# A change to a kernel

A Trainium2 kernel in raw Bass. Each change is traced through the code before it is run; then its result is given, and at the end why.

## The inputs

From the reference program:

~~~python
D_MODEL = 1024
BATCH = 1
SEQ = 512
DEPTH = 1
LRU_WIDTH = D_MODEL * 5 // 4
LRU_HEADS = 10
LRU_HEAD_DIM = LRU_WIDTH // LRU_HEADS
LRU_C = 8.0
LRU_CONV = 4
POOL_WIDTH = D_MODEL
POOL_WINDOWS = (2, 4, 8, 16)
POOL_GROUPS = len(POOL_WINDOWS)
POOL_GROUP_DIM = POOL_WIDTH // POOL_GROUPS
N_BRANCHES = 2
IN_WIDTH = LRU_WIDTH + POOL_WIDTH + N_BRANCHES * D_MODEL
D_FF = D_MODEL * 11 // 4
FFN_CONV = 3
RMS_EPS = 1e-6
SSM_WIDTH = 512
SSM_GROUP = 16
SSM_GROUPS = SSM_WIDTH // SSM_GROUP
SSM_STATE = 64
ATT_HEADS = 8
ATT_HEAD_DIM = 64
ATT_WIDTH = ATT_HEADS * ATT_HEAD_DIM
KV_LATENT = 128
IDX_HEADS = 4
IDX_HEAD_DIM = 64
TOPK_MAX = 256
Q_BLOCK = 128
FFN_HIDDEN = ((-(-8 * D_MODEL // 3) + 255) // 256) * 256
IN_SIZES = (SSM_WIDTH, ATT_WIDTH, KV_LATENT, IDX_HEADS * IDX_HEAD_DIM, IDX_HEAD_DIM, IDX_HEADS, D_MODEL, D_MODEL)
D_IN = sum(IN_SIZES)
EPS = 1e-6
_drawn_inputs = setup_inputs
def setup_inputs(seed=0):
    out = dict(first_inputs(seed))
    for name, value in second_inputs(seed + 1).items():
        if name != "x":
            out[name + "_2"] = value
    return out
def setup_inputs(seed=0):
    import zlib
    import numpy as np
    out = dict(_drawn_inputs(seed))
    spreads = {}
    factors = {'b_gate': 8.0,
     'ba_f': 8.0,
     'bx_f': 8.0,
     'ba_b': 8.0,
     'bx_b': 8.0,
     'b_pool': 8.0,
     'conv_f_b': 7.528,
     'b_mod_2': 5.779,
     'norm1_g_2': 8.0,
     'ssm_a_re_2': 64.0,
     'ssm_a_im_2': 64.0,
     'ssm_log_dt_2': 64.0,
     'ssm_b_re_2': 64.0,
     'ssm_b_im_2': 64.0,
     'ssm_c_re_2': 64.0,
     'ssm_c_im_2': 64.0,
     'b_ssm_glu_2': 46.898,
     'kv_norm_g_2': 8.0,
     'idx_k_norm_g_2': 8.0,
     'norm2_g_2': 3.892}
    for name, (base, spread) in spreads.items():
        noise = np.random.default_rng([zlib.crc32(name.encode()), seed]).standard_normal(out[name].shape)
        drawn = base * np.exp(spread * noise) if base else spread * noise
        out[name] = jnp.asarray(drawn.astype(out[name].dtype))
    for name, factor in factors.items():
        out[name] = (out[name] * factor).astype(out[name].dtype)
    return out
~~~

## The kernel

This version passes the check below. Parts that the changes do not touch are left out, as marked.

~~~python
from contextlib import ExitStack
import numpy as np
import concourse.bass as bass
from concourse import mybir
F32 = mybir.dt.float32
F32R = mybir.dt.float32r
ALU = mybir.AluOpType
ACT = mybir.ActivationFunctionType
S = 512
UB = 8
NRAW = 4
NHI = 4
NLO = 4
NBLK = 1976
NUNIT = NBLK // UB
# ... lines 16 to 67 left out
NMB, NMC = 5, 10
# ... lines 69 to 78 left out
        self.events, self.gone, self.home, self.before, self.real = {}, {}, {}, {}, False
# ... lines 80 to 88 left out
    def at(self, *name):
        return self.events[name] if self.real else self.events.get(name, (None, 0))
    def freed(self, *name):
        most = {}
        for b in self.before[name]:
            for sem, n in self.gone[b] if self.real else self.gone.get(b, ()):
                if n > most.get(id(sem), (sem, 0))[1]:
                    most[id(sem)] = (sem, n)
        return list(most.values())
class Sig:
    def __init__(self, book, sem, by=1):
        self.book, self.sem, self.by, self.n = book, sem, by, 0
    def tick(self, name=None, *freed):
        self.n += self.by
        if name:
            self.book.note(name, (self.sem, self.n))
        self.release(*freed)
        return self.sem, self.by
    def note(self, *name):
        self.book.note(name, (self.sem, self.n))
    def release(self, *freed):
        for f in freed:
            self.book.free(f, (self.sem, self.n))
# ... lines 112 to 115 left out
        self.eng, self.seen = eng, {}
    def wait_ge(self, *events):
        for sem, value in events:
            if value > self.seen.get(id(sem), 0):
                self.seen[id(sem)] = value
                self.eng.wait_ge(sem, value)
# ... lines 122 to 127 left out
class Units:
# ... lines 129 to 137 left out
    def ahead(self, b=None):
        last = min((self.blocks if b is None else b) // UB + self.depth, NUNIT)
        out = list(range(self.next, last))
        self.next = max(self.next, last)
        return out
class Kit:
    def __init__(self, nc, top, x_d, w_d, mod_d, cond_d, vec_d, cst_d, inv_d, ssm_d, uk_d, spill_d,
# ... lines 145 to 148 left out
        self.cond_d, self.xs_d = cond_d, xs_d
        self.ssm_d, self.uk_d, self.spill_d, self.tab_d, self.out_d = (
            ssm_d, uk_d, spill_d, tab_d, out_d)
        self.plan = []
        self.book = book = Book()
        self.at, self.freed = book.at, book.freed
        def sig(name, by=1):
            s = Sig(book, top.enter_context(nc.semaphore(name)), by)
            self.sigs.append(s)
            return s
        self.sigs = []
        self.pe_done, self.act_done = sig("pe_done"), sig("act_done")
        self.dve_done, self.pool_done = sig("dve_done"), sig("pool_done")
        self.w_hi, self.w_neg = sig("w_hi"), sig("w_neg")
        self.w_lo = [sig(f"w_lo{i}", 16) for i in range(NLO)]
        self.raw_in = [sig(f"raw_in{i}", 16) for i in range(NRAW)]
        self.mod_in = [sig(f"mod_in{i}", 16) for i in range(NMB + NMC)]
        self.x_out = [sig(f"x_out{i}", 16) for i in range(8)]
        self.x_in = [sig(f"x_in{i}", 16) for i in range(8)]
        self.cond_in = sig("cond_in", 16)
# ... lines 169 to 174 stand in the diff
        self.y_out = [sig(f"y_out{i}", 16) for i in range(2)]
        def sb(name, shape, dt=F32):
            return top.enter_context(nc.sbuf_tensor(name, shape, dt))
        self.banks = [top.enter_context(nc.psum_tensor(f"ps{i}", [128, S], F32))[:, :]
                      for i in range(NBANK)]
        self.raw = sb("raw", [128, NRAW, UB * 128])
# ... lines 181 to 185 left out
        self.ident, self.ones, self.tri = (self.cst[:, i, :] for i in range(3))
# ... lines 187 to 190 left out
    def vc(self, name, j=0, n=1):
        return self.vec[:, VOFF[name] + j:VOFF[name] + j + n]
    def sm(self, name, j=0, n=1):
        return self.sml[:, SOFF[name] + j:SOFF[name] + j + n]
# ... lines 195 to 200 left out
    def sb(self, *name):
        return self.place(*self.book.home[name])[0]
    def sr(self, *name):
        return self.place(*self.book.home[name])[1]
    def ps(self, *name):
        return self.banks[self.bank[name]]
# ... lines 207 to 210 left out
def layout(k):
    home, before = k.book.home, k.book.before
# ... lines 213 to 216 left out
        before[name] = [o for o in dict.fromkeys(old) if o is not None]
    def take(*name):
        i, old = free.pop(0)
        put(name, i, 1, [old])
    def run(names, n, top=False):
        have = dict(free)
        i = next(i for i in sorted(have, reverse=top) if all(i + j in have for j in range(n)))
        free[:] = [f for f in free if not i <= f[0] < i + n]
        if len(names) == 1:
            put(names[0], i, n, [have[i + j] for j in range(n)])
        else:
            for j, name in enumerate(names):
                put(name, i + j, 1, [have[i + j]])
    def give(*name):
        i, n = home[name]
        free.extend((i + j, name) for j in range(n))
    def pair(*name):
        take(*name, "hi")
        take(*name, "lo")
    def give_pair(*name):
        give(*name, "hi")
        give(*name, "lo")
    def squares(n, m, keep=0):
        take("sq", n, m)
        if m != keep:
            give("sq", n, m)
    def rows(n):
        give("sq", n, 0)
    def normed(n, pairs):
        run([(pairs, m, h) for m in range(8) for h in ("hi", "lo")], 16)
        for m in range(8):
            take("nf", n, m)
            give("nf", n, m)
    for m in range(8):
        take("x0", m)
    run([("inv",)], 4)
# ... lines 253 to 255 left out
    normed(1, "h1")
# ... lines 257 to 302 left out
    for m in range(8):
        give_pair("h1", m)
    for m in range(8):
        squares(2, m)
    for m in range(8):
        give_pair("mg1", m)
    rows(2)
# ... lines 310 to 316 stand in the diff
            yield
        run([("trig",)], 2)
        take("tq")
        yield
        run([("tabw",)], 4, top=True)
# ... lines 322 to 347 left out
    for m in range(8):
        take("xw", m)
    for m in range(8):
# ... lines 351 to 353 left out
        if m == 4:
            for n in (0, 1):
# ... lines 356 to 377 stand in the diff
            take("q3", s)
            take("q4", s)
# ... lines 380 to 383 left out
            if s:
                outputs(s - 1)
# ... lines 386 to 392 stand in the diff
    def dsa():
        take("qi", 0)
# ... lines 395 to 458 left out
    def gates():
        for g in range(16):
            for _ in range(3):
                yield
            take("gate", g)
            give("gate", g)
            if g == 15:
                for m in range(8):
                    give_pair("u", m)
                run([("cond", 1)], 2, top=True)
                for i in range(7):
                    run([("mc", i)], 2, top=True)
            yield
    def glu():
        for m in range(8):
            take("sg", m)
            take("side", m)
            for _ in range(3):
                yield
            give("sg", m)
            yield
# ... lines 480 to 483 left out
    for j in range(4):
        give_pair("ys", j)
    take("sg", 8)
    take("sg", 9)
    for m in range(8):
# ... lines 489 to 494 stand in the diff
        give_pair("att", j)
    for m in range(8):
        squares(5, m)
    for m in range(8):
        give_pair("mg2", m)
    rows(5)
    normed(5, "h5")
# ... lines 502 to 517 left out
def tensor_engine(k, T):
    at, sb, sr, done = k.at, k.sb, k.sr, k.pe_done
# ... lines 520 to 524 left out
    def take(*tile):
        i, old = free.pop(0)
        k.bank[tile] = i
        k.book.before[tile] = [old] if old else []
        T.wait_ge(*k.freed(*tile))
        return k.banks[i]
    def give(*tile):
        free.append((k.bank[tile], tile))
# ... lines 533 to 548 left out
    def tile(w, m, ks, pair, norms=()):
# ... lines 550 to 649 left out
    done.release(*[("h2", i, h) for i in range(8) for h in ("hi", "lo")])
    def turn_b(c):
        b = take("s5_turn", c)
# ... lines 653 to 659 stand in the diff
        tile("w_down", m, range(22), "act1", [3, "g"] if m == 7 else ())
# ... lines 661 to 666 stand in the diff
    keep_warm(256)
    to_rows(3)
    keep_warm(480, 256)
# ... lines 670 to 698 stand in the diff
            yield
            if s:
# ... lines 701 to 707 stand in the diff
        tile("w_in_2", 10, range(8), "u")
        yield
# ... lines 710 to 712 left out
        T.wait_ge(at("kw"))
# ... lines 714 to 724 left out
        for t in (3, 2, 1):
            kmax = 128 * (t + 1)
            for hh in range(4):
                rows = slice(64 * (hh % 2), 64 * (hh % 2) + 64)
                b = take("rel_ps", t, hh)
                T.wait_ge(at("qi", hh // 2), at("ki"), at("ki_2"))
                matmul(b[:, 0:kmax], sb("qi", hh // 2)[rows, 128 * t:128 * t + 128],
                       sb("kw")[rows, 0:kmax], start=True, stop=True).then_inc(
                    *done.tick(("rel_ps", t, hh)))
                give("rel_ps", t, hh)
            for rnd in (2, 5, 8, 11, 14):
# ... lines 736 to 742 left out
                elif t == 3 and rnd == 8:
                    b = take("ck_turn")
                    T.wait_ge(at("ck"))
# ... lines 746 to 755 left out
        def latent(hh):
            rows = slice(64 * (hh % 2), 64 * (hh % 2) + 64)
# ... lines 758 to 777 left out
        for hh in range(8):
            rows = slice(64 * (hh % 2), 64 * (hh % 2) + 64)
# ... lines 780 to 810 left out
    def gates():
        for g in range(16):
            b = take("w_in_2", 12 + g)
            for i in range(8):
                block(("w_in_2", 12 + g), i, "u", b, i == 0, i == 7)
                if i in (1, 3, 5):
                    yield
            give("w_in_2", 12 + g)
            if g == 15:
                done.release(*[("u", i, h) for i in range(8) for h in ("hi", "lo")])
            yield
    def glu():
        for m in range(8):
            bs = [take("w_ssm_glu_2", 8 + m), take("w_ssm_glu_2", m)]
            for b, o in zip(bs, (8 + m, m)):
                for i in range(4):
                    block(("w_ssm_glu_2", o), i, "ys", b, i == 0, i == 3)
                    if i == 1:
                        yield
                give("w_ssm_glu_2", o)
                yield
# ... lines 832 to 859 left out
def scalar_engine(k, A):
    at, sb, sr, ps, freed, vc, sm, done = k.at, k.sb, k.sr, k.ps, k.freed, k.vc, k.sm, k.act_done
    act = A.eng.activation
    units = Units(NHI, NHI)
# ... lines 864 to 874 left out
    def weights(n):
        rounded_weights(units.due(n))
    def square(n, m, src, made, scale=1.0, last=False):
        if last:
            A.eng.preload_act_table(ACT.Sqrt)
        A.wait_ge(at(*made), *freed("sq", n, m))
        act(sb("sq", n, m), src, ACT.Square, scale=scale).then_inc(*done.tick(("sq", n, m)))
    def root(n, width):
        A.wait_ge(at("sums", n))
        act(sm("r", 4 * ROOTS.index(n), 4), ps("sums", n)[:, 0:4], ACT.Sqrt, bias=EPS,
            scale=1.0 / width).then_inc(*done.tick(("root", n), ("sums", n)))
    def rounded(pair, m, src, made):
        A.wait_ge(at(*made), *freed(pair, m, "hi"))
        act(sr(pair, m, "hi"), src, ACT.Copy).then_inc(*done.tick((pair, m, "hi")))
    def normed(n, pair, shift=None):
# ... lines 890 to 893 left out
                act(sr(pair, m, "hi"), sb("nf", n, m), ACT.Identity, bias=shift(m)).then_inc(
                    *done.tick((pair, m, "hi")))
            else:
                act(sr(pair, m, "hi"), sb("nf", n, m), ACT.Copy).then_inc(
                    *done.tick((pair, m, "hi")))
# ... lines 899 to 925 left out
    for kind, i in MIX:
# ... lines 927 to 935 left out
        elif kind == "lru_in":
# ... lines 937 to 939 left out
            act(sb("xa", i), ps("w_in", i), ACT.Identity, bias=vc("conv_a_b", i),
                scale=vc("conv_a_w", 20 + i)).then_inc(*done.tick(("xa_tap", i)))
        elif kind == "lru":
# ... lines 943 to 948 left out
            for d in range(2):
                A.wait_ge(at("rr", d, i), at("lam"), *freed("th", d, i))
                act(sb("th", d, i), sb("rr", d, i), ACT.Tanh,
                    scale=sm("half8", 10 * d + i)).then_inc(*done.tick(("th", d, i)))
            for d in range(2):
                A.wait_ge(at("th", d, i))
                act(sb("rr", d, i), sb("rr", d, i), ACT.Exp,
                    scale=sm("neg8", 10 * d + i)).then_inc(*done.tick(("decay", d, i)))
# ... lines 957 to 996 left out
    def up(j):
# ... lines 998 to 1000 left out
        act(sb("up", j), ps("w_up", j), ACT.Identity, bias=vc("conv_f_b", j),
            scale=vc("conv_f_w", 44 + j)).then_inc(*done.tick(("up_tap", j)))
# ... lines 1003 to 1011 left out
    for m in range(8):
        weights(22)
        square("g", m, sb("xw", m), ("x", 3, m), scale=vc("g_final", m), last=m == 7)
        if m < 7:
# ... lines 1016 to 1024 stand in the diff
    root(3, 1024)
    normed(3, "u", lambda m: sm("mod", m))
    for j in range(4):
# ... lines 1028 to 1033 stand in the diff
                j = s // 4
                A.wait_ge(at("s5_skip", j))
                act(sb("xs", j), sb("xs", j), ACT.Gelu_apprx_tanh).then_inc(
# ... lines 1037 to 1042 stand in the diff
            if s:
                outputs(s - 1)
                yield
        outputs(15)
        yield
    def proj(tile, w, scale=1.0, made=None):
        weights(8)
        A.wait_ge(at("w_in_2", w), *freed(*tile))
        act(sb(*tile), ps("w_in_2", w), ACT.Copy, scale=scale).then_inc(
            *done.tick(made or tile, ("w_in_2", w)))
    def dsa():
# ... lines 1054 to 1060 left out
        act(sm("wi", 0, 16).rearrange("p (t n) -> p t n", t=4),
            ps("kw_turn").rearrange("p (t n) -> p t n", t=4)[:, :, 64:68], ACT.Copy,
            scale=0.5).then_inc(*done.tick(("wi",), ("kw_turn",)))
# ... lines 1064 to 1069 left out
        A.eng.dma_start(sb("kw")[64:128], sb("kw")[0:64]).then_inc(*k.ki_in.tick(("ki_2",)))
# ... lines 1071 to 1110 left out
        for hh in range(8):
# ... lines 1112 to 1125 left out
            act(sb("o", hh), ps("o_ps", hh), ACT.Copy).then_inc(
# ... lines 1127 to 1130 left out
    def gates():
        for g in range(16):
            for _ in range(3):
                weights(2)
                yield
            weights(2)
            A.wait_ge(at("w_in_2", 12 + g), *freed("gate", g))
            act(sb("gate", g), ps("w_in_2", 12 + g), ACT.Sigmoid).then_inc(
                *done.tick(("gate", g), ("w_in_2", 12 + g)))
            A.wait_ge(at("gate", g))
            A.eng.dma_start(k.spill_d[g], sb("gate", g)).then_inc(
                *k.gate_io[g].tick(("gate_out", g), ("gate", g)))
            yield
    def glu():
        for m in range(8):
# ... lines 1146 to 1151 left out
            act(sb("side", m), ps("w_ssm_glu_2", 8 + m), ACT.Sigmoid,
                bias=vc("b_ssm_glu_2", 8 + m)).then_inc(
# ... lines 1154 to 1159 left out
    steps = {"d": dsa(), "s": s5(), "g": gates(), "u": glu()}
    for c in ORDER:
        next(steps[c], None)
    for m in range(8):
        weights(4)
# ... lines 1165 to 1171 stand in the diff
        if j > 1:
            weights(8)
# ... lines 1174 to 1176 left out
        if j > 1:
            weights(8)
# ... lines 1179 to 1195 stand in the diff
    scan, copy, memset = V.eng.tensor_tensor_scan, V.eng.tensor_copy, V.eng.memset
    reciprocal = V.eng.reciprocal
# ... lines 1198 to 1202 left out
    def square(n, m, x, made):
        V.wait_ge(at(*made), *freed("sq", n, m))
        tt(sb("sq", n, m), x, x, ALU.mult).then_inc(*done.tick(("sq", n, m)))
# ... lines 1206 to 1209 left out
    def rest(pair, m, src, *freed_by):
        V.wait_ge(at(pair, m, "hi"), *freed(pair, m, "lo"))
        tt(sr(pair, m, "lo"), src, sr(pair, m, "hi").bitcast(F32), ALU.subtract).then_inc(
            *done.tick((pair, m, "lo"), *freed_by))
    def halves(pair, m, src, *freed_by):
        V.wait_ge(done.now(), *freed(pair, m, "hi"))
        copy(sr(pair, m, "hi"), src).then_inc(*done.tick((pair, m, "hi")))
        rest(pair, m, src, *freed_by)
    def normed(n, pair, xname, made, gain, shift=None):
        for m in range(8):
            V.wait_ge(at("rows", n), at(*made, m), *freed("nf", n, m))
            stt(sb("nf", n, m), sb(xname, m), gain(m), ps("rows", n), ALU.mult,
                ALU.mult).then_inc(*done.tick(("nf", n, m), *([("rows", n)] if m == 7 else [])))
            if shift:
                V.wait_ge(at(pair, m, "hi"), *freed(pair, m, "lo"))
                stt(sr(pair, m, "lo"), sb("nf", n, m), shift(m), sr(pair, m, "hi").bitcast(F32),
                    ALU.add, ALU.subtract).then_inc(*done.tick((pair, m, "lo"), ("nf", n, m)))
            else:
                rest(pair, m, sb("nf", n, m), ("nf", n, m))
# ... lines 1229 to 1351 left out
    def constants():
# ... lines 1353 to 1421 left out
        q1, q2 = sb("tq")[:, 0:256], sb("tq")[:, 256:512]
# ... lines 1423 to 1461 left out
    def mod_step(n=1):
        nonlocal steps
        for u in range(steps, steps + n):
# ... lines 1465 to 1467 left out
            last = 19 <= u < 24 or u >= 38
# ... lines 1469 to 1498 left out
    def up(j):
        f, b = sb("up", j), ps("w_up", j)
        V.wait_ge(at("up_tap", j))
        stt(f[:, 1:S], b[:, 0:S - 1], vc("conv_f_w", j), f[:, 1:S], ALU.mult, ALU.add).then_inc(
# ... lines 1503 to 1511 left out
    for j in range(22):
# ... lines 1513 to 1518 left out
        if j == 11:
# ... lines 1520 to 1525 left out
            tt(sm("gs1", 0, 8), sm("gs1", 0, 8), vc("g_final", 0, 8), ALU.mult).then_inc(
# ... lines 1527 to 1529 left out
    glu_1(21)
    def s5_matrices():
# ... lines 1532 to 1538 stand in the diff
        tt(bre, bre, bc(cre, 32), ALU.mult).then_inc(*done.tick())
        tt(bim, bim, bc(cre, 32), ALU.mult).then_inc(*done.tick())
# ... lines 1541 to 1548 stand in the diff
            *done.tick(("x", 3, m), ("w_down", m)))
        add_square("g", m)
        if m == 7:
            square(3, 7, sb("xw", 7), ("x", 3, 7))
        add_square(3, m)
# ... lines 1554 to 1559 stand in the diff
    V.wait_ge(done.now())
    tt(r2, r2, b[:, 4:8], ALU.add).then_inc(*done.tick(("mean2",), ("sums", 3)))
# ... lines 1562 to 1565 left out
    normed(3, "u", "xw", ("x", 3), lambda m: sm("gs1", m), lambda m: sm("mod", m))
    for m in range(8):
# ... lines 1568 to 1573 stand in the diff
                j = s // 4
                V.wait_ge(at("s5_y", j), at("xs", j))
                stt(sb("xs", j), sb("xs", j), vc("ssm_d_2", j), ps("s5_y", j), ALU.mult,
                    ALU.add).then_inc(*done.tick(("s5_skip", j), ("s5_y", j)))
        for s in range(16):
            q1, q2, q3, q4 = (sb(f"q{i}", s) for i in (1, 2, 3, 4))
# ... lines 1580 to 1585 stand in the diff
            V.wait_ge(at("bu", 1, s), *freed("q2", s))
            tt(q2, im, tn, ALU.mult).then_inc(*done.tick(("turn_re", s)))
            V.wait_ge(*freed("q3", s))
            tt(q3, im, tc, ALU.mult).then_inc(*done.tick(None, ("bu", 1, s)))
            V.wait_ge(*freed("q4", s))
            tt(q4, re, tn, ALU.mult).then_inc(*done.tick(("turn_im", s), ("bu", 0, s)))
# ... lines 1592 to 1594 left out
            scan(q1, mag, q1, 0.0, ALU.mult, ALU.add).then_inc(*done.tick(("scan_re", s)))
            V.wait_ge(at("turned_im", s))
            scan(q3, mag, q3, 0.0, ALU.mult, ALU.add).then_inc(*done.tick(("scan_im", s)))
            V.wait_ge(at("scan_im", s))
            tt(q2, tn, q3, ALU.mult).then_inc(*done.tick())
            V.wait_ge(at("scan_re", s))
            tt(q4, tn, q1, ALU.mult).then_inc(*done.tick())
            tt(q1, tc, q1, ALU.mult).then_inc(*done.tick(("back_re", s)))
            tt(q3, tc, q3, ALU.mult).then_inc(
# ... lines 1604 to 1611 left out
    def dsa():
# ... lines 1613 to 1618 left out
        V.wait_ge(at("rows", "ki"), at("kw_turn"))
        stt(sb("kw")[0:64], sb("kw")[0:64], vc("idx_k_norm_g_2")[0:64], ps("rows", "ki")[0:64],
            ALU.mult, ALU.mult).then_inc(*done.tick(("ki",), ("rows", "ki")))
# ... lines 1622 to 1714 left out
    def glu():
        for m in range(8):
            yield
            yield
            yield
            V.wait_ge(at("glu_gate", m), at("w_ssm_glu_2", m))
            stt(sb("side", m), ps("w_ssm_glu_2", m), vc("b_ssm_glu_2", m), sb("side", m), ALU.add,
                ALU.mult).then_inc(*done.tick(("glu_out", m), ("w_ssm_glu_2", m)))
            if m > 3:
                mod_step()
            yield
# ... lines 1726 to 1729 left out
    for m in range(8):
# ... lines 1731 to 1733 left out
            *done.tick(None, ("w_attn_proj_2", m)))
        V.wait_ge(done.now(), at("side", m))
# ... lines 1736 to 1743 stand in the diff
    for m in range(8):
        gated_add(16, m, "w_out_2", 4, 5, 5)
        if m < 6:
            mod_step(2)
        if m == 6:
            mod_bias(24, 16)
            V.wait_ge(at("mod_cols", 24))
            stt(sm("gs2", 0, 8), sm("mod", 32, 8), 1.0, vc("norm2_g_2", 0, 8), ALU.add,
# ... lines 1752 to 1758 stand in the diff
            *done.tick(("f2", j), ("w_ffn_up_2", j)))
        rest("act2", j, sb("f2", j), ("f2", j))
# ... lines 1761 to 1765 left out
        gated_add(40, m, "w_ffn_down_2", 5, 6, 6)
# ... lines 1767 to 1773 stand in the diff
    tt = P.eng.tensor_tensor
    units = Units(NLO, 1)
    def halves(due):
        for u in due:
            P.wait_ge(at("w_neg", u))
            P.eng.dma_start(k.wlo[:, u % NLO, :].bitcast(F32), k.raw[:, u % NRAW, :],
                            accum_op=ALU.add).then_inc(*k.w_lo[u % NLO].tick(("w_lo", u)))
    def weights(n):
        halves(units.due(n))
    def normed():
        halves(units.ahead())
        weights(32)
    P.eng.dma_start(k.vec[:, :], k.vec_d).then_inc(*k.vec_in.tick(("vec",)))
    P.eng.dma_start(k.ident, k.cst_d[0]).then_inc(*k.ident_in.tick(("ident",)))
    P.eng.dma_start(k.tri, k.cst_d[1]).then_inc(*k.tri_in.tick(("tri",)))
    P.wait_ge(at("w_hi", 0))
    tt(k.wlo[:, 0, :], k.raw[:, 0, :], k.whi[:, 0, :].bitcast(F32), ALU.subtract).then_inc(
# ... lines 1791 to 1801 left out
    weights(70 + 8 + 10 + 64)
# ... lines 1803 to 1814 stand in the diff
                j = s // 4
# ... lines 1816 to 1823 stand in the diff
            P.wait_ge(at("turn_re", s))
            tt(q1, q1, q2, ALU.add).then_inc(*done.tick(("turned_re", s)))
            P.wait_ge(at("turn_im", s))
            tt(q3, q3, q4, ALU.subtract).then_inc(*done.tick(("turned_im", s)))
            yield
            P.wait_ge(at("back_re", s))
            tt(q1, q1, q2, ALU.subtract).then_inc(*done.tick(("z_re", s), ("q2", s)))
            P.wait_ge(at("back_im", s))
            tt(q3, q3, q4, ALU.add).then_inc(*done.tick(("z_im", s), ("q4", s)))
# ... lines 1833 to 1839 left out
    def dsa():
# ... lines 1841 to 1858 left out
    def gates():
        while True:
            weights(2)
            yield
    def glu():
        for m in range(8):
            for _ in range(3):
                weights(2)
                yield
            weights(2)
            P.wait_ge(at("glu_out", m), at("sg", m))
            tt(sb("side", m), sb("side", m), sb("sg", m), ALU.mult).then_inc(
                *done.tick(("side", m), ("sg", m)))
            yield
# ... lines 1873 to 1880 left out
    normed()
# ... lines 1882 to 1890 stand in the diff
        if u < NUNIT:
            if u >= NRAW:
                Q.wait_ge(at("w_lo", u - NRAW), at("w_hi", u - NRAW))
            dma(k.raw[:, u % NRAW, :], k.w_d[u]).then_inc(*k.raw_in[u % NRAW].tick(("raw", u)))
    def weights(n):
        for u in units.due(n):
            load(u + NRAW)
    def normed():
        for u in units.ahead():
            load(u + NRAW)
        weights(32)
    for m in range(4, 8):
        dma(sb("x0", m), k.x_d[m]).then_inc(*k.x_in[m].tick(("x0", m)))
# ... lines 1904 to 1907 left out
    dma(k.inv, k.inv_d).then_inc(*k.inv_in.tick(("inv",)))
# ... lines 1909 to 1919 left out
    def load_mod(n=1):
        nonlocal loads
        for u in range(loads, loads + n):
            last = u - (NMB if u < 24 else NMC)
            fresh = u < NMB or 24 <= u < 24 + NMC
            Q.wait_ge(*(freed(*mod_home(u)) if fresh else [at("mod_used", last)]))
            i = u % NMB if u < 24 else NMB + (u - 24) % NMC
            dma(sb(*mod_home(u)), k.mod_d[u]).then_inc(*k.mod_in[i].tick(("mod", u)))
        loads += n
    def store_table(s):
        Q.wait_ge(at("tab_made", s))
        dma(k.tab_d[s], sb("tabw")[:, 2 * S * (s % 2):2 * S * (s % 2 + 1)]).then_inc(
            *k.tab_out[s % 2].tick(("tab_out", s), *([("tabw",)] if s > 13 else [])))
    def load_cond(i):
        Q.wait_ge(*freed("cond", i))
        dma(sb("cond", i), k.cond_d).then_inc(*k.cond_in.tick(("cond_row", i)))
    def save_x(m):
        Q.wait_ge(at("x", 2, m))
        dma(k.xs_d[m], sb("x", m)).then_inc(*k.x_out[m].tick(("x_saved", m), ("x", m)))
    for m in range(8):
# ... lines 1940 to 1942 left out
        Q.wait_ge(*freed("x", m))
        dma(sb("x", m), k.x_d[m]).then_inc(*k.x_in[m].tick(("x", 1, m)))
# ... lines 1945 to 1962 left out
            store_table((j - 5) // 2)
# ... lines 1964 to 1980 stand in the diff
            yield
        for t in (3, 2, 1):
            for rnd in (2, 5, 8, 11, 14):
                if t == 3 and rnd == 2:
                    weights(8)
                if t == 3 and rnd == 5:
                    yield
                    yield
                yield
            weights(8)
            yield
        weights(8)
        while True:
            yield
    def gates():
        while True:
            weights(2)
            yield
    def load_gate(g):
        Q.wait_ge(at("gate_out", g), *freed("sg", g))
        dma(sb("sg", g), k.spill_d[g]).then_inc(*k.gate_io[g].tick(("sg", g)))
    def glu():
        for m in range(8):
            load_gate(m)
            for i in range(4):
                weights(2)
                if i == 3:
                    if m == 1:
# ... lines 2009 to 2015 stand in the diff
            left -= 1
        if c in parts and (c != "g" or left >= 0):
            next(parts[c], None)
    load_gate(8)
    load_gate(9)
# ... lines 2021 to 2026 stand in the diff
    for m in range(8):
# ... lines 2028 to 2030 left out
    normed()
# ... lines 2032 to 2035 left out
            load_mod()
# ... lines 2037 to 2055 stand in the diff
            k.book.real = real
            for s in k.sigs:
                s.n = 0
            def eng(e):
                return Eng(e if real else Counting())
            tensor_engine(k, eng(nc.tensor))
            scalar_engine(k, eng(nc.scalar))
# ... lines 2063 to 2066 left out
def lay_out(inputs, plan):
# ... lines 2068 to 2108 left out
        lo = np.clip(t - wd // 2, 0, S - 1)
        hi = np.clip(t + wd // 2 - 1, 0, S - 1)
        inv[:, g, :] = (1.0 / (hi - lo + 1)).astype(np.float32)
    ssm = np.zeros((128, 4, 16, 32), np.float32)
# ... lines 2113 to 2121 left out
    mod = one["w_mod_2"].T.reshape(48, 128, 1024)
# ... lines 2123 to 2130 left out
def program(nc):
# ... lines 2132 to 2135 left out
    xs = nc.dram_tensor("xs", (8, 128, S), F32, kind="Internal").ap()
# ... lines 2137 to 2146 left out
~~~

## The check

Each version is built for the chip and then run in the instruction-level simulator with its race detector on. The run must end, and the outputs must be finite and agree with the reference within bounds. A version can fail by a data race, a semaphore race, a deadlock, NaN or inf, wrong values, a read of memory that it has not written, or a refusal by the build. The simulator fills memory that was never written with NaN and refuses most reads of bytes that still belong to an earlier tile.

## Change 1, to the kernel above

~~~diff
--- before.py
+++ after.py
@@ -169,6 +169,8 @@
         self.vec_in, self.ident_in, self.tri_in, self.inv_in = (
             sig(n, 16) for n in ("vec_in", "ident_in", "tri_in", "inv_in"))
         self.ssm_in, self.uk_in, self.ki_in = (sig(n, 16) for n in ("ssm_in", "uk_in", "ki_in"))
+        self.wst_in = sig("wst_in", 16)
+        self.st_in = [sig(f"st_in{i}", 16) for i in range(8)]
         self.tab_out = [sig(f"tab_out{i}", 16) for i in range(2)]
         self.tab_in = [sig(f"tab_in{i}", 16) for i in range(3)]
         self.gate_io = [sig(f"gate_io{i}", 16) for i in range(16)]
@@ -310,7 +312,8 @@
     normed(2, "h2")
     for m in range(8):
         give("x", m)
-    run([("ssm",)], 6, top=True)
+    run([("ssm_b",)], 2, top=True)
+    run([("ssm_c",)], 2, top=True)
     run([("uk",)], 2, top=True)
     def constants():
         for _ in range(8):
@@ -356,22 +359,41 @@
                 take("sq5", n)
             for n in (0, 1):
                 give("sq5", n)
+        if m == 5:
+            for h in ("hi", "lo"):
+                run([("bt", h)], 2)
+            give("ssm_b")
     for j in range(22):
         give_pair("act1", j)
+    run([("wst",)], 8)
+    for h in ("hi", "lo"):
+        give("bt", h)
     give("sq", "g", 0)
     rows(3)
     normed(3, "u")
+    for m in range(8):
+        give("xw", m)
     for j in range(4):
         take("xs", j)
     run([("tbuf",)], 6)
+    def stacks(j):
+        pair("xq", j)
+        for s in range(4 * j, 4 * j + 4):
+            take("st", s)
+        give_pair("xq", j)
     def s5():
         def outputs(s):
-            give("q1", s)
-            give("q3", s)
+            for q in (s - 1, s) if s % 2 else ():
+                give("q1", q)
+                give("q3", q)
             if s % 4 == 3:
                 pair("ys", s // 4)
                 give("xs", s // 4)
+        stacks(0)
         for s in range(16):
+            if s % 4 == 2 and s < 14:
+                stacks(s // 4 + 1)
+            give("st", s)
             take("q1", s)
             take("q2", s)
             yield
@@ -386,7 +408,8 @@
                 yield
         outputs(15)
         yield
-        give("ssm")
+        give("ssm_c")
+        give("wst")
         give("tbuf")
         for i in range(7, NMC):
             run([("mc", i)], 2, top=True)
@@ -489,6 +512,7 @@
         if m < 6:
             take("sg", m + 10)
         give("sg", m + 8)
+        take("xz", m)
         pair("mg2", m)
         give("side", m)
     for j in range(4):
@@ -653,7 +677,8 @@
         T.wait_ge(at("s5_b"))
         for j in range(4):
             mm = transpose(b[:, 128 * j:128 * j + 128],
-                           k.ssm[:, c, 4 * j:4 * j + 4, :].rearrange("p s n -> p (s n)"), k.ident)
+                           k.ssm_b[:, c, 4 * j:4 * j + 4, :].rearrange("p s n -> p (s n)"),
+                           k.ident)
         mm.then_inc(*done.tick(("s5_turn", c)))
         give("s5_turn", c)
     for m in range(8):
@@ -661,6 +686,7 @@
         if m == 5:
             turn_b(0)
             turn_b(1)
+            done.release(("ssm_b",))
     done.release(*[("act1", i, h) for i in range(22) for h in ("hi", "lo")])
     keep_warm(480, 256)
     sums([3, "g"], 7)
@@ -670,29 +696,29 @@
     first(FIRST_IN_2, "u")
     to_rows("g")
     def s5():
-        def outputs(s):
-            j, i = divmod(s, 4)
-            rows = slice(32 * i, 32 * i + 32)
-            if i == 0:
+        def outputs(last):
+            if last % 2 == 0:
+                return
+            j, i = divmod(last, 4)
+            if i == 1:
                 take("s5_y", j)
             y = k.ps("s5_y", j)
-            T.wait_ge(at("z_re", s), at("z_im", s))
-            matmul(y[rows], k.ssm[:, 2, s, :], sb("q1", s), start=True, stop=False,
-                   tile_position=(0, 32 * i))
-            matmul(y[rows], k.ssm[:, 3, s, :], sb("q3", s), start=False, stop=True,
-                   tile_position=(0, 32 * i)).then_inc(
-                *done.tick(("s5_y_part", s), ("q1", s), ("q3", s)))
+            for c, z in ((0, "q1"), (1, "q3")):
+                for s in (last - 1, last):
+                    col = 32 * (s % 4)
+                    T.wait_ge(at("z_im" if c else "z_re", s))
+                    matmul(y[col:col + 32], k.ssm_c[:, c, s, :], sb(z, s), start=c == 0, stop=c == 1,
+                           tile_position=(0, col)).then_inc(*done.tick(None, (z, s)))
             if i == 3:
                 done.note("s5_y", j)
                 give("s5_y", j)
         for s in range(16):
             j, i = divmod(s, 4)
-            rows = slice(32 * i, 32 * i + 32)
             for c in range(2):
                 b = take("bu", c, s)
-                T.wait_ge(at("xs", j), at("s5_bt", 1))
-                matmul(b, k.bt[rows, c, j, :], sb("xs", j)[rows], start=True,
-                       stop=True).then_inc(*done.tick(("bu", c, s)))
+                T.wait_ge(at("wst"), at("st", s))
+                matmul(b, k.wst[0:96, i, c, j, :], sr("st", s)[0:96], start=True,
+                       stop=True).then_inc(*done.tick(("bu", c, s), *([("st", s)] if c else [])))
                 give("bu", c, s)
             yield
             yield
@@ -701,7 +727,7 @@
                 outputs(s - 1)
                 yield
         outputs(15)
-        done.release(("ssm",))
+        done.release(("ssm_c",), ("wst",))
         yield
     def dsa():
         tile("w_in_2", 9, range(8), "u")
@@ -1016,9 +1042,9 @@
             square(3, m, sb("xw", m), ("x", 3, m))
         if m == 5:
             for c in range(2):
-                A.wait_ge(at("s5_turn", c), *freed("ssm"))
-                act(k.bt[:, c].rearrange("p j n -> p (j n)"), ps("s5_turn", c),
-                    ACT.Copy).then_inc(*done.tick(("s5_bt", c), ("s5_turn", c)))
+                A.wait_ge(at("s5_turn", c), *freed("bt", "hi"))
+                act(sr("bt", "hi")[:, S * c:S * c + S], ps("s5_turn", c), ACT.Copy).then_inc(
+                    *done.tick(("bt_hi", c)))
     A.wait_ge(at("mean2"))
     act(sm("r2", 0, 4), sm("r2", 0, 4), ACT.Sqrt, bias=EPS * EPS, scale=1.0 / 1024).then_inc(
         *done.tick(("root2",)))
@@ -1028,6 +1054,8 @@
         A.wait_ge(at("w_in_2", j), *freed("xs", j))
         act(sb("xs", j), ps("w_in_2", j), ACT.Copy).then_inc(
             *done.tick(("xs", j), ("w_in_2", j)))
+        if j == 0:
+            rounded("xq", 0, sb("xs", 0), ("xs", 0))
     def s5():
         def outputs(s):
             if s % 4 == 3:
@@ -1037,6 +1065,8 @@
                     *done.tick(("s5_gelu", j)))
                 rounded("ys", j, sb("xs", j), ("s5_gelu", j))
         for s in range(16):
+            if s % 4 == 2 and s < 14:
+                rounded("xq", s // 4 + 1, sb("xs", s // 4 + 1), ("xs", s // 4 + 1))
             yield
             yield
             yield
@@ -1165,7 +1195,7 @@
         rounded("mg2", m, sb("side", m), ("merge2", m))
     for m in range(8):
         weights(8)
-        square(5, m, sb("xw", m), ("x", 5, m), last=m == 7)
+        square(5, m, sb("xz", m), ("x", 5, m), last=m == 7)
     root(5, 1024)
     normed(5, "h5", lambda m: sm("mod", 24 + m))
     for j in range(22):
@@ -1179,17 +1209,17 @@
         rounded("act2", j, sb("f2", j), ("f2", j))
     for m in range(8):
         weights(22)
-        square(6, m, sb("xw", m), ("x", 6, m), last=m == 7)
+        square(6, m, sb("xz", m), ("x", 6, m), last=m == 7)
         if m < 2:
             A.wait_ge(*freed("xg", m))
-            act(sb("xg", m), sb("xw", m), ACT.Copy, scale=vc("final_g_2", m)).then_inc(
+            act(sb("xg", m), sb("xz", m), ACT.Copy, scale=vc("final_g_2", m)).then_inc(
                 *done.tick(("xg", m)))
     root(6, 1024)
     A.wait_ge(at("rows", "6 again"), *freed("row", 6))
     act(sb("row", 6), ps("rows", "6 again"), ACT.Copy).then_inc(*done.tick(("row", 6)))
     for m in (1, 3, 5, 7):
         A.wait_ge(at("x", 7, m))
-        A.eng.dma_start(k.out_d[m], sb("xw", m)).then_inc(*k.y_out[1].tick(("y", m)))
+        A.eng.dma_start(k.out_d[m], sb("xz", m)).then_inc(*k.y_out[1].tick(("y", m)))
 def vector_engine(k, V):
     at, sb, sr, ps, freed, vc, sm, done = k.at, k.sb, k.sr, k.ps, k.freed, k.vc, k.sm, k.dve_done
     tt, ts, stt = V.eng.tensor_tensor, V.eng.tensor_scalar, V.eng.scalar_tensor_tensor
@@ -1532,7 +1562,7 @@
         tv = sb("sq5", 0).rearrange("p (s n) -> p s n", s=16)
         t2v = sb("sq5", 1).rearrange("p (s n) -> p s n", s=16)
         cre, cim = sm("cre", 0, 16), sm("cim", 0, 16)
-        bre, bim = k.ssm[:, 0], k.ssm[:, 1]
+        bre, bim = k.ssm_b[:, 0], k.ssm_b[:, 1]
         V.wait_ge(at("s5_coef"), at("ssm"), *freed("sq5", 0), *freed("sq5", 1))
         tt(tv, bre, bc(cim, 32), ALU.mult).then_inc(*done.tick())
         tt(t2v, bim, bc(cim, 32), ALU.mult).then_inc(*done.tick())
@@ -1541,8 +1571,8 @@
         V.wait_ge(done.now())
         tt(bre, bre, t2v, ALU.subtract).then_inc(*done.tick())
         tt(bim, bim, tv, ALU.add).then_inc(*done.tick())
-        ts(k.ssm[:, 3], k.ssm[:, 3], -1.0, None, ALU.mult).then_inc(
-            *done.tick(("s5_b",), ("sq5", 0), ("sq5", 1), ("ssm",)))
+        ts(k.ssm_c[:, 1], k.ssm_c[:, 1], -1.0, None, ALU.mult).then_inc(
+            *done.tick(("s5_b",), ("sq5", 0), ("sq5", 1)))
     for m in range(8):
         V.wait_ge(at("w_down", m), at("x_back", m))
         tt(sb("xw", m), sb("xw", m), ps("w_down", m), ALU.add).then_inc(
@@ -1554,6 +1584,12 @@
         next(consts, None)
         if m == 4:
             s5_matrices()
+        if m == 5:
+            for c in range(2):
+                half = slice(S * c, S * c + S)
+                V.wait_ge(at("bt_hi", c), *freed("bt", "lo"))
+                tt(sr("bt", "lo")[:, half], ps("s5_turn", c), sr("bt", "hi")[:, half].bitcast(F32),
+                   ALU.subtract).then_inc(*done.tick(("bt_lo", c), ("s5_turn", c)))
     r2, b = k.factor(3, 0, 4), ps("sums", 3)
     V.wait_ge(at("sums", 3))
     ts(r2, b[:, 0:4], EPS, None, ALU.mult).then_inc(*done.tick())
@@ -1568,6 +1604,7 @@
         V.wait_ge(at("rows", "g"), at("x", 3, m))
         stt(sb("xw", m), sb("xw", m), vc("g_final", m), ps("rows", "g"), ALU.mult,
             ALU.mult).then_inc(*done.tick(("x", 4, m), *([("rows", "g")] if m == 7 else [])))
+    rest("xq", 0, sb("xs", 0))
     def s5():
         def outputs(s):
             if s % 4 == 3:
@@ -1580,6 +1617,8 @@
             o = 2 * S * (s % 3)
             tc, tn = sb("tbuf")[:, o:o + S], sb("tbuf")[:, o + S:o + 2 * S]
             re, im = ps("bu", 0, s), ps("bu", 1, s)
+            if s % 4 == 2 and s < 14:
+                rest("xq", s // 4 + 1, sb("xs", s // 4 + 1))
             yield
             V.wait_ge(at("bu", 0, s), at("tab", s), *freed("q1", s))
             tt(q1, re, tc, ALU.mult).then_inc(*done.tick())
@@ -1736,8 +1775,8 @@
         tt(f, f, fb, ALU.add).then_inc(*done.tick(("merge2", m), ("sg", m + 8)))
         rest("mg2", m, f, ("side", m))
     def gated_add(col, m, w, old, new, n):
-        V.wait_ge(at(w, m), at("x", old, m))
-        stt(sb("xw", m), ps(w, m), sm("mod", col + m), sb("xw", m), ALU.mult, ALU.add).then_inc(
+        V.wait_ge(at(w, m), at("x_back_2", m) if old == 4 else at("x", old, m))
+        stt(sb("xz", m), ps(w, m), sm("mod", col + m), sb("xz", m), ALU.mult, ALU.add).then_inc(
             *done.tick(("x", new, m), (w, m)))
         add_square(n, m)
     V.wait_ge(at("mod_cols", 0))
@@ -1752,7 +1791,7 @@
                 ALU.mult).then_inc(*done.tick(("gain2",)))
     inverse(5)
     V.wait_ge(at("gain2"))
-    normed(5, "h5", "xw", ("x", 5), lambda m: sm("gs2", m), lambda m: sm("mod", 24 + m))
+    normed(5, "h5", "xz", ("x", 5), lambda m: sm("gs2", m), lambda m: sm("mod", 24 + m))
     for j in range(22):
         V.wait_ge(at("silu", j), at("w_ffn_up_2", j))
         tt(sb("f2", j), ps("w_ffn_up_2", j), sb("f2", j), ALU.mult).then_inc(
@@ -1767,7 +1806,7 @@
     inverse(6)
     for m in range(2, 8):
         V.wait_ge(at("rows", 6), at("x", 6, m))
-        stt(sb("xw", m), sb("xw", m), vc("final_g_2", m), ps("rows", 6), ALU.mult,
+        stt(sb("xz", m), sb("xz", m), vc("final_g_2", m), ps("rows", 6), ALU.mult,
             ALU.mult).then_inc(*done.tick(("x", 7, m)))
 def gpsimd_engine(k, P):
     at, sb, sr, freed, done = k.at, k.sb, k.sr, k.freed, k.pool_done
@@ -1803,12 +1842,15 @@
     normed()
     weights(8 * 40)
     weights(8 * 22)
-    normed()
     def load_table(s):
         if s < 16:
             P.wait_ge(*([at("back_im", s - 3)] if s > 2 else freed("tbuf")), at("tab_out", s))
             P.eng.dma_start(sb("tbuf")[:, 2 * S * (s % 3):2 * S * (s % 3 + 1)],
                             k.tab_d[s]).then_inc(*k.tab_in[s % 3].tick(("tab", s)))
+    halves(units.ahead())
+    for s in range(3):
+        load_table(s)
+    weights(32)
     def s5():
         def outputs(s):
             if s % 4 == 3:
@@ -1816,8 +1858,6 @@
                 P.wait_ge(at("ys", j, "hi"), *freed("ys", j, "lo"))
                 tt(sr("ys", j, "lo"), sb("xs", j), sr("ys", j, "hi").bitcast(F32),
                    ALU.subtract).then_inc(*done.tick(("ys", j, "lo"), ("xs", j)))
-        for s in range(3):
-            load_table(s)
         for s in range(16):
             q1, q2, q3, q4 = (sb(f"q{i}", s) for i in (1, 2, 3, 4))
             yield
@@ -1882,9 +1922,9 @@
     weights(42 * 8 - 16 + 8 * 22)
     for m in range(2):
         P.wait_ge(at("row", 6), at("xg", m), at("sq", 6, m))
-        tt(sb("xw", m), sb("xg", m), sb("row", 6), ALU.mult).then_inc(*done.tick(("x", 7, m)))
+        tt(sb("xz", m), sb("xg", m), sb("row", 6), ALU.mult).then_inc(*done.tick(("x", 7, m)))
 def sync_engine(k, Q):
-    at, sb, freed = k.at, k.sb, k.freed
+    at, sb, sr, freed = k.at, k.sb, k.sr, k.freed
     dma = Q.eng.dma_start
     units = Units(NRAW - 1)
     def load(u):
@@ -1964,17 +2004,48 @@
     for m in range(8):
         Q.wait_ge(*freed("xw", m), at("x_saved", m))
         dma(sb("xw", m), k.xs_d[m]).then_inc(*k.x_in[m].tick(("x_back", m)))
-    Q.wait_ge(*freed("ssm"))
-    dma(k.ssm, k.ssm_d).then_inc(*k.ssm_in.tick(("ssm",)))
+    Q.wait_ge(*freed("ssm_b"), *freed("ssm_c"))
+    dma(k.ssm_b, k.ssm_d[:, 0:2]).then_inc(*k.ssm_in.tick())
+    dma(k.ssm_c, k.ssm_d[:, 2:4]).then_inc(*k.ssm_in.tick(("ssm",)))
     Q.wait_ge(*freed("uk"))
     dma(k.uk, k.uk_d).then_inc(*k.uk_in.tick(("uk",)))
     for m in range(8):
         weights(22)
         if m:
             store_table(8 + m)
-    normed()
+    for u in units.ahead():
+        load(u + NRAW)
+    Q.wait_ge(*freed("wst"), at("bt_hi", 1), at("bt_lo", 1))
+    for i in range(4):
+        for h, part in enumerate(("hi", "hi", "lo")):
+            dma(sr("wst")[32 * h:32 * h + 32, 2 * S * i:2 * S * (i + 1)].bitcast(F32),
+                sr("bt", part)[32 * i:32 * i + 32].bitcast(F32)).then_inc(
+                *k.wst_in.tick(("wst",) if i == 3 and h == 2 else None, ("bt", part)))
+    weights(32)
+    def stacks(j):
+        for s in range(4 * j, 4 * j + 4):
+            i = s % 4
+            Q.wait_ge(*freed("st", s), at("xq", j, "hi"), at("xq", j, "lo"))
+            for h, part in enumerate(("hi", "lo", "hi")):
+                dma(sr("st", s)[32 * h:32 * h + 32].bitcast(F32),
+                    sr("xq", j, part)[32 * i:32 * i + 32].bitcast(F32)).then_inc(
+                    *k.st_in[s % 8].tick(("st", s) if h == 2 else None, ("xq", j, part)))
+    def s5():
+        stacks(0)
+        for s in range(16):
+            if s % 4 == 2 and s < 14:
+                stacks(s // 4 + 1)
+            yield
+            yield
+            yield
+            if s:
+                yield
+        yield
     def dsa():
         weights(16)
+        for m in range(8):
+            Q.wait_ge(at("x", 4, m))
+            dma(k.xs_d[m], sb("xw", m)).then_inc(*k.x_out[m].tick(("x_saved_2", m), ("xw", m)))
         yield
         weights(8)
         for _ in range(6):
@@ -2009,7 +2080,7 @@
                         load_cond(1)
                     load_mod((0, 3, 3, 2, 2, 0, 1, 1)[m])
                 yield
-    parts = {"d": dsa(), "g": gates(), "u": glu()}
+    parts = {"d": dsa(), "s": s5(), "g": gates(), "u": glu()}
     left = 64
     for c in ORDER:
         if c == "g":
@@ -2021,6 +2092,8 @@
     for m in range(8):
         if m < 6:
             load_gate(m + 10)
+        Q.wait_ge(*freed("xz", m), at("x_saved_2", m))
+        dma(sb("xz", m), k.xs_d[m]).then_inc(*k.x_in[m].tick(("x_back_2", m)))
         weights(4)
         if m in (0, 2):
             load_mod()
@@ -2037,19 +2110,20 @@
     weights(8 * 22)
     for m in (0, 2, 4, 6):
         Q.wait_ge(at("x", 7, m))
-        dma(k.out_d[m], sb("xw", m)).then_inc(*k.y_out[0].tick(("y", m)))
+        dma(k.out_d[m], sb("xz", m)).then_inc(*k.y_out[0].tick(("y", m)))
     for g in range(16):
         Q.wait_ge(at("sg", g))
     for m in range(8):
-        Q.wait_ge(at("x_back", m))
+        Q.wait_ge(at("x_back_2", m))
     Q.wait_ge(at("y", 6), at("y", 7))
 def build(nc, *tensors):
     with ExitStack() as top:
         k = Kit(nc, top, *tensors)
         layout(k)
         k.inv = k.sb("inv").rearrange("p (g n) -> p g n", g=4)
-        k.ssm = k.sb("ssm")[:, 0:2048].rearrange("p (c s n) -> p c s n", c=4, s=16)
-        k.bt = k.sb("ssm")[:, 2048:3072].rearrange("p (c j n) -> p c j n", c=2, j=4)
+        k.ssm_b, k.ssm_c = (k.sb(n).rearrange("p (c s n) -> p c s n", c=2, s=16)
+                            for n in ("ssm_b", "ssm_c"))
+        k.wst = k.sr("wst").rearrange("p (i c j n) -> p i c j n", i=4, c=2, j=4)
         k.uk = k.sb("uk").rearrange("p (c n) -> p c n", c=2)
         k.pt = k.sb("pt").rearrange("p (k n) -> p k n", k=4)
         for real in (False, True):
~~~

### Trace

1. Hunks in order.
- Kit: adds `wst_in` and `st_in[0..7]`, each counting by 16.
- layout: `ssm` (6 slots) becomes `ssm_b` and `ssm_c` (2 each). New tiles are `bt` hi/lo (2 each), `wst` (8), `xq` pairs, `st` and `xz`. `xw` is given back before `xs`, and q1/q3 are given back in twos.
- PE: `turn_b` reads `ssm_b`; `s5` multiplies 96-row `wst` by `st`; outputs go in pairs.
- ACT: writes `bt` hi and rounds `xq`; `xw` becomes `xz`.
- DVE: `bt` lo, `rest("xq", …)`, `xz`.
- Pool: `normed()` is split and the table loads move forward.
- SP: split ssm load, `wst` and `st` copies, x saved and reloaded as `xz`.
- build: new views.

2. Shapes. `ssm_b` is 2·512 = 1024 columns, and 2·16·32 = 1024. `bt` is 1024 columns: ACT writes `[S*c : S*c+S]`, c = 0, 1, filling it. `wst` is 8·512 = 4096 = 4·2·4·128. The copy for i = 1, h = 2 puts bt lo partitions 32..63 into wst partitions 64..95, columns 1024..2047. The matmul reads `wst[0:96, i, c, j, :]` against `sr("st", s)[0:96]`, so rows 96..127, never written, are never read.

3. Is the arithmetic right? Stationary parts are hi, hi, lo and moving parts are hi, lo, hi. The sum is hi·hi + hi·lo + lo·hi, the usual split product. Group i of block j takes partitions 32i on both sides, as the old `rows` did. The values agree.

4. bt chain. DVE `s5_matrices` at m = 4 ticks `s5_b`; PE turns at m = 5. ACT waits `at("s5_turn", c)` and ticks `bt_hi`. DVE waits `at("bt_hi", c)`, takes one PSUM input and one SBUF input, and only then releases `s5_turn`. The two engines therefore take one bank in turn, and c = 0 and c = 1 hold separate banks. `ssm_b` is released by PE after both turns, which had waited for DVE's writes.

5. Ssm load: two DMAs share `ssm_in`, but only the second is named, so the wait is 32, the whole sum. A partial count cannot satisfy it. `ssm_c[:, 1]` is negated in the `s5_b` instruction, which PE awaited in `turn_b`, before outputs.

6. wst wait: twelve DMAs give 192, and only the last carries `("wst",)`, so PE waits for all twelve. Sources are ready through `at("bt_hi", 1), at("bt_lo", 1)`.

7. Can `freed` see a partial sum? Each copy also frees `("bt", part)`: the last hi copy stands at 176, the last lo copy at 192. A taker holding only bt-hi slots would wait 176 while the twelfth DMA may be in flight. The Trainium skill's DMA page says two DMAs sharing a semaphore can fill each other's count. `give("bt", h)` appends to a FIFO behind the act1 slots still free, so `take` reaches these late. `run` takes the lowest indices, however, and `normed(3, "u")` could land there. A run holding hi and lo together (such as `tbuf`) waits for the maximum, 192. The slot indices depend on left-out lines, so this remains a possibility.

8. st counts: three DMAs per s give 48. `xq` lo is freed at 32, `xq` hi at 48. Is 32 ever awaited with the third copy pending? The xq slots go to the back of the FIFO. A later q tile on DVE comes after `at("bu", …)`, and a later gate after `w_in_2` from PE. If PE has by then passed `at("st", s)` at 48 for that group, the wait is already ordered. With a short free list it would not be; the length is not printed.

9. Reuse of `st_in[s % 8]`: st 8 shares with st 0. SP awaits xq 2. ACT rounds xq 2 at s = 6, after `outputs(3)` at s = 4. That awaits `s5_skip` 0, hence `s5_y` 0, hence PE past st 0..3. For st 12, xq 3 is rounded at s = 10, after outputs(7). Increments of the two rounds cannot mix.

10. xs in place. DVE's `rest("xq", j+1)` at s = 4j+2 reads xs before the later skip overwrites it. It waits for ACT's hi, so ACT's read is over as well. The SP copies wait for hi and lo, so freeing xq from the copies covers DVE's read of hi.

11. PE outputs, last = 1: take `s5_y` 0; c = 0 writes quadrants 0 and 1 with start, then c = 1 adds to both. last = 3 takes quadrants 2 and 3. The PSUM page scopes the clear to bank × quadrants written, so neither start clears another's sum. q1/q3 are freed per matmul and given back only at odd s, matching layout.

12. Yields: SP `s5` gives 16·3 + 15 + 1 = 64, as ACT does. SP's `next(parts[c], None)` has a default, so a further "s" would do nothing; ORDER is left out.

13. Residual. SP waits `at("x", 4, m)`, DVE's last write, then stores to `xs_d[m]`; DVE had awaited `x_back`, so the earlier read is finished. The reload waits `x_saved_2`; `gated_add` with old == 4 waits `x_back_2`. Squares, normed, Pool's final product and both output DMAs name `xz`. No printed later reader keeps `xw`.

14. Pool: tables 0..2 now precede `weights(32)`. Could `freed("tbuf")` need something after PE's first w_in_2 tiles? `xw` is given before `run([("tbuf",)], 6)`. If tbuf landed on xw slots, Pool would await x_saved_2, which SP stores only after its own `weights(32)`, whose loads wait for halves that Pool makes after the tables: a cycle. It turns on slot indices. Act1, bt and norm slots would be safe, being freed earlier.

15. Weighing. No printed line gives a certain fault. Open possibilities are a tbuf-on-xw deadlock and a partial `wst_in` wait of 176. The riskiest new access is the `st` copy from xq, closed by `at("xq", j, "hi"), at("xq", j, "lo")` and PE's wait for 48. The forecast is a pass, with deadlock and semaphore race as the next candidates.

Verdict before the run: it passes the check (chance of passing: 62 in 100).

### Result

The version failed with a semaphore race.

~~~text
SemaphoreRace: Activation (I-8578) waits for semaphore $153 wst_in >= 176, which can be met by SP (I-13801) (incremented it to 16), SP (I-13802) (incremented it to 32), SP (I-13803) (incremented it to 48), SP (I-13804) (incremented it to 64), SP (I-13805) (incremented it to 80), SP (I-13806) (incremented it to 96), SP (I-13807) (incremented it to 112), SP (I-13808) (incremented it to 128), SP (I-13809) (incremented it to 144), SP (I-13810) (incremented it to 160), SP (I-13811) (incremented it to 176) and also by SP (I-13802) (incremented it to 32), SP (I-13803) (incremented it to 48), SP (I-13804) (incremented it to 64), SP (I-13805) (incremented it to 80), SP (I-13806) (incremented it to 96), SP (I-13807) (incremented it to 112), SP (I-13808) (incremented it to 128), SP (I-13809) (incremented it to 144), SP (I-13810) (incremented it to 160), SP (I-13811) (incremented it to 176), SP (I-1
~~~

## Why change 1 failed

Another version passed the same check. Against the failing version:

~~~diff
--- before.py
+++ after.py
@@ -245,7 +245,11 @@
     def rows(n):
         give("sq", n, 0)
     def normed(n, pairs):
-        run([(pairs, m, h) for m in range(8) for h in ("hi", "lo")], 16)
+        if n == 5:
+            for m in range(8):
+                pair(pairs, m)
+        else:
+            run([(pairs, m, h) for m in range(8) for h in ("hi", "lo")], 16)
         for m in range(8):
             take("nf", n, m)
             give("nf", n, m)
@@ -371,11 +375,11 @@
     give("sq", "g", 0)
     rows(3)
     normed(3, "u")
-    for m in range(8):
-        give("xw", m)
     for j in range(4):
         take("xs", j)
     run([("tbuf",)], 6)
+    for m in range(8):
+        give("xw", m)
     def stacks(j):
         pair("xq", j)
         for s in range(4 * j, 4 * j + 4):
@@ -2020,7 +2024,8 @@
         for h, part in enumerate(("hi", "hi", "lo")):
             dma(sr("wst")[32 * h:32 * h + 32, 2 * S * i:2 * S * (i + 1)].bitcast(F32),
                 sr("bt", part)[32 * i:32 * i + 32].bitcast(F32)).then_inc(
-                *k.wst_in.tick(("wst",) if i == 3 and h == 2 else None, ("bt", part)))
+                *k.wst_in.tick(("wst",) if i == 3 and h == 2 else None))
+    k.wst_in.release(("bt", "hi"), ("bt", "lo"))
     weights(32)
     def stacks(j):
         for s in range(4 * j, 4 * j + 4):
@@ -2029,7 +2034,8 @@
             for h, part in enumerate(("hi", "lo", "hi")):
                 dma(sr("st", s)[32 * h:32 * h + 32].bitcast(F32),
                     sr("xq", j, part)[32 * i:32 * i + 32].bitcast(F32)).then_inc(
-                    *k.st_in[s % 8].tick(("st", s) if h == 2 else None, ("xq", j, part)))
+                    *k.st_in[s % 8].tick(("st", s) if h == 2 else None))
+            k.st_in[s % 8].release(("xq", j, "hi"), ("xq", j, "lo"))
     def s5():
         stacks(0)
         for s in range(16):
~~~

SP issues twelve copies into `wst` with no wait between them, each adding 16 to `wst_in`. Every tick also frees `("bt", part)`. The last copy from bt hi is the eleventh (`i == 3`, h = 1), so that tile's release stands at 11·16 = 176, while the twelfth copy carries the count to 192. An ACT instruction whose destination took a bt-hi slot therefore waits for 176. The message lists two sets that meet it: copies I-13801 to I-13811, and a set that begins at I-13802. Any eleven of twelve suffice, so the wait does not prove that all hi copies are done. Which tile ACT was about to write is not named.

The rule comes from the message and from the Trainium skill's DMA page: completion is not FIFO, and DMAs in flight on one semaphore can fill each other's count.

Hunk 3 cures it. The ticks free nothing, and `k.wst_in.release(("bt", "hi"), ("bt", "lo"))` after the loop records 192 for both, which only all twelve copies reach. Hunk 4 does the same for `xq` at each s.

A chip is exposed too (not run). With sixteen engines per copy, fifteen that finished twelve give 180, above 176, while one lags and still reads bt hi; ACT would overwrite its source.

The trace in hindsight. Step 7 had the fault: "A taker holding only bt-hi slots would wait 176 while the twelfth DMA may be in flight." It then set it aside with "`take` reaches these late". That was not counted. From the return of the 44 act1 slots to the end of `stacks(0)` the layout hands out 50 slots: `wst` 8, `u` 16, `nf` 8, `xs` 4, `tbuf` 6, `qi` 2 and `stacks(0)` 6. How many of these are act1 slots is not printed, because `run` takes the lowest free indices and the rest of the free list is left out. Late reuse helps if the wait comes after a wait for 192, in that engine or in another one that it has since waited on. The printed tick, freeing on every copy, showed a release below the final count; step 15 ranked it as merely possible.

Step 8 left the same pattern open: `xq` lo released at 32 of each 48. The message does not reach it, and the passing version removes it through hunk 4.

Step 14's `tbuf` on `xw` slots has not been shown in the failing version (not run). The passing version excludes it: hunk 2 gives `xw` back only after `run([("tbuf",)], 6)`.

To carry over. When several DMAs in flight share one semaphore, check each release recorded on it as well as the named event: a tile freed at a count below the last one issued gives its next owner a wait that the other DMAs can meet, unless their increments are ordered after that wait or after the increments it counts.
